# A change to a kernel

A Trainium2 kernel in Tile. Each change is traced through the code before it is run; then its result is given, and at the end why.

## The inputs

From the reference program:

~~~python
D_MODEL = 1024
BATCH = 1
SEQ = 256
DEPTH = 2
GRID_W = 64
CTX_LEN = 256
CHUNK = 128
CONV_W = 5
RMS_EPS = 1e-6
LN_EPS = 1e-5
ROPE_BASE = 10000.0
SSD_HEADS = 16
SSD_HEAD_DIM = 64
SSD_INNER = SSD_HEADS * SSD_HEAD_DIM
SSD_GROUPS = 4
SSD_STATE = 128
SSD_CONV_DIM = SSD_INNER + 2 * SSD_GROUPS * SSD_STATE
RET_HEADS = 4
RET_QK_DIM = 128
RET_V_DIM = 256
RET_QK = RET_HEADS * RET_QK_DIM
RET_V = RET_HEADS * RET_V_DIM
AB_IN_SIZES = (SSD_INNER, SSD_CONV_DIM, SSD_HEADS, RET_QK, RET_QK, RET_V, RET_V)
AB_IN = sum(AB_IN_SIZES)
AB_SPLITS = tuple(sum(AB_IN_SIZES[:i + 1]) for i in range(len(AB_IN_SIZES) - 1))
AB_OUT = SSD_INNER + RET_V
MLSTM_HEADS = 4
MLSTM_INNER = 2 * D_MODEL
MLSTM_HEAD_DIM = MLSTM_INNER // MLSTM_HEADS
QKV_BLOCK = 4
N_QKV_BLOCKS = MLSTM_INNER // QKV_BLOCK
N_GATES = 4 * MLSTM_HEADS
FFN_HIDDEN = -(-(8 * D_MODEL) // (3 * 256)) * 256
N_EVEN = (DEPTH + 1) // 2
N_ODD = DEPTH // 2
kernel_name = 'hybrid_ssd_retention_mlstm_dit'
~~~

The reference program's inputs, by name, type and shape:

~~~text
x: float32 [1, 256, 1024]
c: float32 [1, 1024]
ctx: float32 [1, 256, 1024]
c_ctx: float32 [1024]
ada_w: float32 [2, 1024, 6144]
ada_b: float32 [2, 6144]
norm_mix_w: float32 [2, 1024]
norm_ffn_w: float32 [2, 1024]
ffn_w1: float32 [2, 1024, 2816]
ffn_w3: float32 [2, 1024, 2816]
ffn_w2: float32 [2, 2816, 1024]
ab_in_w: float32 [1, 1024, 6160]
ab_conv_w: float32 [1, 5, 2048]
ab_conv_b: float32 [1, 2048]
ssd_dt_bias_f: float32 [1, 16]
ssd_dt_bias_b: float32 [1, 16]
ssd_a_log_f: float32 [1, 16]
ssd_a_log_b: float32 [1, 16]
ssd_d: float32 [1, 16]
ssd_norm_w: float32 [1, 1024]
ret_logit_f: float32 [1, 4]
ret_logit_b: float32 [1, 4]
ab_out_w: float32 [1, 2048, 1024]
ml_up_w: float32 [1, 1024, 4096]
ml_conv_w: float32 [1, 5, 2048]
ml_conv_b: float32 [1, 2048]
ml_wq: float32 [1, 512, 4, 4]
ml_wk: float32 [1, 512, 4, 4]
ml_wv: float32 [1, 512, 4, 4]
ml_gate_w: float32 [1, 6144, 16]
ml_gate_b: float32 [1, 16]
ml_norm_w: float32 [1, 2048]
ml_skip: float32 [1, 2048]
ml_down_w: float32 [1, 2048, 1024]
final_norm_w: float32 [1024]
~~~

## The kernel

This version passes the check below. Parts that the changes do not touch are left out, as marked.

~~~python
import math
from contextlib import ExitStack
import numpy as np
import concourse.bass as bass
from concourse import mybir
from concourse._compat import with_exitstack
F32 = mybir.dt.float32
F32R = mybir.dt.float32r
AF = mybir.ActivationFunctionType
ALU = mybir.AluOpType
AX = mybir.AxisListType
PSUM = bass.MemoryType.PSUM
DRAM = bass.MemoryType.DRAM
P = 128
D = 1024
KD = 8
T = 512
NCH = 4
# ... lines 19 to 21 left out
RMS_EPS = 1e-6
# ... lines 23 to 28 left out
def host_pack(i):
    a = {k: np.asarray(v) for k, v in i.items()}
    o = {}
    tok = np.concatenate([a["ctx"][0], a["x"][0]], axis=0)
    o["xt"] = np.ascontiguousarray(tok.T.reshape(KD, P, T).transpose(1, 0, 2)).reshape(P, KD * T)
    o["cvec"] = np.concatenate([a["c"][0], a["c_ctx"]])[None]
# ... lines 35 to 41 stand in the diff
    win = []
    s = lambda b, n: slice(b, b + n)
# ... lines 44 to 57 left out
    o["wdt"] = _mtile(w, s(3072, 16), all8)
# ... lines 59 to 87 left out
    cw = a["ab_conv_w"][0].reshape(5, 16, P).transpose(2, 1, 0).reshape(P, 80)
# ... lines 89 to 93 left out
    ], axis=1)
# ... lines 95 to 104 left out
        np.eye(P, dtype=np.float32), tri_u, tri_l,
        (j // 4 == n // 4).astype(np.float32),
    ], axis=1)
# ... lines 108 to 114 left out
        np.concatenate([cc, cc], axis=0), np.concatenate([-ss, ss], axis=0)], axis=1).astype(np.float32)
# ... lines 116 to 133 left out
RC = {"dtb": 0, "alog": 32, "ssdd": 64, "retl": 80, "gb": 88}
NROW = 104
# ... lines 136 to 146 stand in the diff
@with_exitstack
def tile_hybrid(ctx, tc, A, out, dbg=None):
    nc = tc.nc
    V, S, G, TE = nc.vector, nc.scalar, nc.gpsimd, nc.tensor
    sb = ctx.enter_context(tc.tile_pool(name="sb", bufs=1))
    psp = ctx.enter_context(tc.tile_pool(name="psp", bufs=1, space=PSUM))
    l0 = ExitStack()
    pool = [l0.enter_context(tc.tile_pool(name="l0", bufs=1))]
    dr = ctx.enter_context(tc.tile_pool(name="dr", bufs=1, space=DRAM))
    uid = [0]
    def nm(p):
        uid[0] += 1
        return f"{p}_{uid[0]}"
    def const(shape, name, dt=F32, scoped=False):
        return (pool[0] if scoped else sb).tile(list(shape), dt, tag=name, name=name, bufs=1)
# ... lines 162 to 168 stand in the diff
        return psp.tile(list(shape), F32, tag="mm", name=nm("mm"), bufs=4)
    def scps(shape=(P, 512)):
        return psp.tile(list(shape), F32, tag="sc", name=nm("sc"), bufs=4)
    def dump(name, ap):
        if dbg is not None and name in dbg:
            nc.sync.dma_start(out=dbg[name], in_=ap)
    def f32v(t):
        return t.bitcast(F32)
# ... lines 177 to 278 stand in the diff
            for m in range(lo, hi):
                r += [A["f13"][(l * KF + m) * 2], A["f13"][(l * KF + m) * 2 + 1]]
            r += [A["f2"][(l * 3 + pi) * 8 + m] for m in range(KD)]
# ... lines 282 to 289 stand in the diff
        for i, ((lh, ll), (rh, rl)) in enumerate(pairs):
            TE.matmul(o, lhsT=lh, rhs=rh, start=first and i == 0, stop=False)
            TE.matmul(o, lhsT=lh, rhs=rl, start=False, stop=False)
            TE.matmul(o, lhsT=ll, rhs=rh, start=False, stop=last and i == n - 1)
    def wk(w, k, n=P, o=0):
        return tuple(t[:, k * n + o:k * n + o + P] for t in w)
    def cols(hl, sl):
        return tuple(t[:, sl] for t in hl)
    def rstd_a(accs, t0, t1, scale, eps):
        n = t1 - t0
        p0 = scps()
        for t in range(n):
            for i, a in enumerate(accs):
                TE.matmul(p0[:, t:t + 1], lhsT=a[:, (t0 + t) * P:(t0 + t + 1) * P], rhs=ones[:, 0:1],
                          start=i == 0, stop=i == len(accs) - 1)
        r = sb.tile([P, 4], F32, tag="rstd", name=nm("rstd"), bufs=2)
        V.tensor_scalar(out=r[:, :n], in0=p0[:, :n], scalar1=scale, scalar2=eps, op0=ALU.mult, op1=ALU.add)
        tt(G, r[:, :n], r[:, :n], mhalf[:, :n], ALU.pow)
        return r
    def rstd_b(r, n):
        p1 = scps()
        for t in range(n):
            TE.matmul(p1[:, t * P:(t + 1) * P], lhsT=r[:, t:t + 1].to_broadcast([P, P]), rhs=ident,
                      start=True, stop=True)
        return p1
    class Acc:
        def __init__(self, eng):
            self.acc, self.eng, self.tail = s2("acc"), eng, {}
        def add(self, m, sl):
            if m == 0:
                S.activation(self.acc[:, sl], xt[:, m, sl], AF.Square)
                return
            t = s2("sq")
            S.activation(t[:, sl], xt[:, m, sl], AF.Square)
            if m < KD - 1:
                tt(self.eng, self.acc[:, sl], self.acc[:, sl], t[:, sl], ALU.add)
            else:
                self.tail[sl.start] = t
        def parts(self, sl):
            return [self.acc, self.tail[sl.start]]
# ... lines 330 to 343 left out
    def h_chunk(hk, k, rb, am, sh, sl):
        n = sl.stop - sl.start
        xn = s2("xn")
        tt(V, xn[:, sl], xt[:, k, sl], rb[:, :n], ALU.mult)
        if sl.start < 256:
            S.activation(xn[:, CT_], xn[:, CT_], AF.Identity, bias=sh[:, k, 1:2], scale=am[:, k, 1:2])
        if sl.stop > 256:
            V.tensor_scalar(out=xn[:, LT_], in0=xn[:, LT_], scalar1=am[:, k, 0:1], scalar2=sh[:, k, 0:1],
                            op0=ALU.mult, op1=ALU.add)
        H, L = hk(sl)
        S.copy(out=H, in_=xn[:, sl])
        tt(V, L, xn[:, sl], f32v(H), ALU.subtract)
    def log1p_exp_neg_abs(o, x, shape, tag):
        e, r = small(tag + "e", shape, 1), small(tag + "r", shape, 1)
        S.activation(e, x, AF.Abs)
        S.activation(e, e, AF.Exp, scale=-1.0)
        V.tensor_scalar(out=r, in0=e, scalar1=2.0, scalar2=None, op0=ALU.add)
        V.reciprocal(out=r, in_=r)
        tt(V, e, e, r, ALU.mult)
        tt(V, r, e, e, ALU.mult)
        V.tensor_scalar(out=o, in0=r, scalar1=1.0 / 15.0, scalar2=None, op0=ALU.mult)
        for c in (13, 11, 9, 7, 5, 3):
# ... lines 366 to 405 stand in the diff
    wdec = const([P, NCH, 2, 16], "wdec", scoped=True)
    aend = const([P, NCH, 2, 16], "aend", scoped=True)
    scr = dr.tile([NCH, 32, P], F32, tag="scr", name="scr")
# ... lines 409 to 414 stand in the diff
        dtt = small("dtt", [P, NCH, 32], 1)
        S.copy(out=dtt, in_=pdt2)
# ... lines 417 to 422 left out
        V.scalar_tensor_tensor(out=dtf, in0=dtx.rearrange("p a b c -> p (a b c)"), scalar=0.0, in1=dtf,
                               op0=ALU.max, op1=ALU.add)
        ea = small("ea", [P, 32], 1)
        S.activation(ea, rowp[:, RC["alog"]:RC["alog"] + 32], AF.Exp)
        la = small("la", [P, NCH, 32], 1)
# ... lines 428 to 433 stand in the diff
            TE.matmul(pcs[:, d], lhsT=tri, rhs=lav[:, d], start=True, stop=True)
        ptot = scps([P, NCH, 2, 16])
        TE.matmul(ptot, lhsT=ones, rhs=la.rearrange("p a (b c) -> p a b c", b=2), start=True, stop=True)
        V.tensor_copy(out=cs.rearrange("p a b c -> p b a c"), in_=pcs)
        S.activation(ecs, cs, AF.Exp)
        S.activation(aend, ptot, AF.Exp)
# ... lines 440 to 445 stand in the diff
        rows = s2("rows")
        V.tensor_copy(out=rows[0:32, :], in_=prow[0:32, :])
        nc.sync.dma_start(out=scr.rearrange("c h t -> h c t"),
# ... lines 449 to 460 stand in the diff
        V.memset(t[:, :, 258:260], 0.0)
    xpi = [0]
    def conv(psum, wname, bname, t):
        x = xp[xpi[0] % 2]
        xpi[0] += 1
        S.copy(out=x[:, :, 2:258], in_=psum.rearrange("p (a b) -> p a b", a=2))
        o = s2("conv", (P, 2, 256))
        S.activation(o, psum.rearrange("p (a b) -> p a b", a=2), AF.Identity, bias=pc(bname, t),
                     scale=pc(wname, t * 5 + 2))
        for k in (0, 1, 3, 4):
# ... lines 471 to 479 stand in the diff
        for sl in (CT_, LT_) if hs[0].packed else (ALL,):
            mm3(p[:, sl], [(wk(w, k), hs[k](sl)) for k in range(KD)])
        return p
    def projB(hs, evac):
        ws = [wnext(), wnext()]
# ... lines 485 to 509 left out
    comb = {}
    def ssd_decay(g):
        hsl = slice(4 * g, 4 * g + 4)
        for c in range(NCH):
# ... lines 514 to 523 left out
            m = s2("comb", (P, 4, P))
            tt(V, m, e[:, 0], e[:, 1], ALU.add)
            comb[(g, c)] = m
# ... lines 527 to 538 stand in the diff
        zs = s4("zs")
# ... lines 540 to 549 stand in the diff
            for c in range(2):
                for f, X in ((0, X0), (1, X1)):
                    TE.transpose(p[:, c, f * P:(f + 1) * P], X[:, (half * 2 + c) * P:(half * 2 + c + 1) * P], ident)
# ... lines 553 to 557 left out
        S.copy(out=btok, in_=pb)
# ... lines 559 to 562 left out
        S.copy(out=sT, in_=pS)
# ... lines 564 to 580 left out
        st = []
# ... lines 582 to 596 left out
        for c0, srcs in ((0, (((1, 0),), ((0, 0),))), (2, (((0, 1), (1, 2)), ((0, 2), (1, 1))))):
# ... lines 598 to 603 left out
            p2 = [scps([P, 2, 256]) for _ in range(nd)]
# ... lines 605 to 624 left out
        V.tensor_scalar(out=ss, in0=ss, scalar1=1.0 / 256.0, scalar2=RMS_EPS, op0=ALU.mult, op1=ALU.add)
# ... lines 626 to 628 left out
        yield
# ... lines 630 to 647 stand in the diff
        tt(G, raw, raw, rope[:, 0, :].unsqueeze(1).to_broadcast([P, 2, 256]), ALU.mult)
# ... lines 649 to 654 stand in the diff
        ready.update(qk=qk, vt=vt, gs=gs)
        projB(hs, lambda c, p: S.activation(gs[:, c, :], p, AF.Silu))
        ready["g"] = True
# ... lines 658 to 667 left out
        V.tensor_copy(out=dm[:, 2, 128:256], in_=ef[:, 128:256])
        V.tensor_copy(out=dm[:, 3, 0:128], in_=eb[:, 256:384])
        tt(G, dm[:, 3, 128:256], ef[:, 0:128], eb[:, 384:512], ALU.add)
        return dm
    def ret_scan(h, ready):
# ... lines 673 to 694 left out
        for st in range(2):
# ... lines 696 to 708 left out
        V.tensor_scalar(out=rs, in0=mv[:, :, 1], scalar1=LN_EPS, scalar2=None, op0=ALU.add)
# ... lines 710 to 720 left out
    def upd(m, p, gate, sl):
        for half, st in ((CT_, 1), (LT_, 0)):
            if sl.start <= half.start and half.stop <= sl.stop:
                o = half.start - sl.start
                V.scalar_tensor_tensor(out=xt[:, m, half], in0=p[:, o:o + 256], scalar=gate[:, m, st:st + 1],
                                       in1=xt[:, m, half], op0=ALU.mult, op1=ALU.add)
    class NormH:
        def __init__(self, acc, am, sh, packed=False):
            self.acc, self.am, self.sh, self.h, self.r, self.rb = acc, am, sh, h_alloc(packed), {}, {}
        def a(self, sl):
            self.r[sl.start] = rstd_a(self.acc.parts(sl), sl.start // P, sl.stop // P, 1.0 / D, RMS_EPS)
        def b(self, sl):
            self.rb[sl.start] = rstd_b(self.r[sl.start], (sl.stop - sl.start) // P)
        def chunk(self, k, sl):
            h_chunk(self.h[k], k, self.rb[sl.start], self.am, self.sh, sl)
    def tail_tiles(ws, act, gate, acc, nrm, ms):
# ... lines 737 to 743 left out
        for i, m in enumerate(ms):
            one(i, m, LT_)
            if i == 0:
                nrm.a(CT_)
            if i == 2:
# ... lines 749 to 763 stand in the diff
                    nrm.b(LT_)
                    for kk in range(KD):
                        nrm.chunk(kk, LT_)
        return ps
    def out_quarter(q):
        while any(q * 4 + k not in yT for k in range(4)):
            bg.step()
        for mp in range(4 if q < 3 else 2):
            w = wnext()
            for m2 in range(2):
                m = mp * 2 + m2
                p = mmps()
                mm3(p, [(wk(w, k, 256, m2 * P), yT[q * 4 + k]) for k in range(4)])
                upd(m, p, mod[0][2], ALL)
# ... lines 778 to 802 stand in the diff
        tt(V, u[:, :n], u[:, :n], p3, ALU.mult)
# ... lines 804 to 808 left out
        S.copy(out=H, in_=u[:, :n])
        tt(V, L, u[:, :n], f32v(H), ALU.subtract)
        return (H, L)
# ... lines 812 to 817 stand in the diff
                if m < 2:
                    p1, p3 = ps[2 * m], ps[2 * m + 1]
# ... lines 820 to 826 stand in the diff
                p = mmps()
                mm3(p, [(wk(w, k), us[k]) for k in range(nk)])
# ... lines 829 to 888 stand in the diff
    vts, ssb = [], []
    pS = {}
    def ml_post(t, p):
        xmH, xmL = s2x("xmH", dt=F32R), s2x("xmL", dt=F32R)
        xm, xc = conv(p, "mw", "mb", t)
        S.copy(out=xmH, in_=p)
# ... lines 895 to 898 left out
        S.copy(out=xcH, in_=xc)
# ... lines 900 to 906 left out
        S.copy(out=bH, in_=b[:, 0:2, :])
        tt(V, bL, b[:, 0:2, :], f32v(bH), ALU.subtract)
        return xm, (xmH, xmL), (xcH, xcL), b, bH, bL
# ... lines 910 to 916 stand in the diff
                      start=True, stop=True)
        S.copy(out=vts[h][:, :, f * P:(f + 1) * P], in_=pv)
        pk = mmps()
        mm3(pk, [((bH[:, 1, :], bL[:, 1, :]), xcp)])
        kH, kL = s2("kH", dt=F32R), s2("kL", dt=F32R)
        S.activation(kH, pk, AF.Copy, scale=512 ** -0.5)
        V.scalar_tensor_tensor(out=kL, in0=pk, scalar=512 ** -0.5, in1=f32v(kH), op0=ALU.mult, op1=ALU.subtract)
        pq = mmps([P, 256])
        mm3(pq, [((bH[:, 0, :], bL[:, 0, :]), cols(xcp, LT_))])
        qhl = s2("qhl", (P, 2, 256), F32R)
        S.copy(out=qhl[:, 0, :], in_=pq)
# ... lines 928 to 935 stand in the diff
        if f == 0:
            pS[h] = [scps() for _ in range(2)]
# ... lines 938 to 942 left out
        if f == 3:
            row = []
            for it in range(2):
                s = s2("S")
                S.copy(out=s, in_=pS[h][it])
# ... lines 948 to 956 stand in the diff
        if t >= 2:
            ml_scores(t - 2, *qkv.pop(t - 2))
    gates = small("gates", [P, NCH, 2, 2, 4], 1)
    bcum = small("bcum", [P, NCH, 2, 4], 1)
    scr2 = dr.tile([2, 4, T], F32, tag="scr2", name="scr2")
    def gate_chain():
        gsb = s2x("gsb")
        S.copy(out=gsb[0:32, :], in_=pgate[0:32, :])
# ... lines 965 to 969 left out
        S.copy(out=gt, in_=pg2)
        gv = gates.rearrange("p a b c d -> p a (b c d)")
# ... lines 972 to 975 left out
        V.tensor_copy(out=fg, in_=gates[:, :, :, 1, :])
        lf = small("lf", [P, NCH, 2, 4], 1)
        log1p_exp_neg_abs(lf, fg, [P, NCH, 2, 4], "lfl")
        lfl, fgl = lf.rearrange("p a b c -> p (a b c)"), fg.rearrange("p a b c -> p (a b c)")
# ... lines 980 to 992 stand in the diff
        pu = scps()
        for c in range(NCH):
            TE.transpose(pu[0:8, c * P:(c + 1) * P], ug[:, c].rearrange("p a b -> p (a b)"), ident)
        us = s2x("us")
# ... lines 997 to 1003 stand in the diff
        nc.sync.dma_start(out=mmask[i], in_=A["mmask"][:, i * T:(i + 1) * T])
    def ml_head(h):
        ur = [s2x("urow") for _ in range(2)]
# ... lines 1007 to 1009 left out
        for it in range(2):
            negm = small("negm", [P, 2], 2)
# ... lines 1012 to 1018 stand in the diff
                V.scalar_tensor_tensor(out=e, in0=e, scalar=1.0, in1=ssb[h][it], op0=ALU.mult, op1=ALU.mult,
                                       accum_out=den[:, d:d + 1])
                pm.append(e)
# ... lines 1022 to 1025 left out
            tt(V, rr, rr, den, ALU.max)
            V.reciprocal(out=rr, in_=rr)
# ... lines 1028 to 1035 stand in the diff
            for c in range(NCH):
                TE.transpose(pp[:, c, :], pms[it][:, c * P:(c + 1) * P], ident)
# ... lines 1038 to 1042 left out
        for it in range(2):
# ... lines 1044 to 1050 left out
            rs = small("rsm", [P, 1], 2)
            V.tensor_scalar(out=rs, in0=mv[:, 1:2], scalar1=LN_EPS, scalar2=None, op0=ALU.add)
            tt(G, rs, rs, mhalf[:, 0:1], ALU.pow)
# ... lines 1054 to 1060 stand in the diff
            for ff in range(2):
                f = f2 * 2 + ff
                for it in range(2):
                    TE.transpose(p[:, ff, it * P:(it + 1) * P], ys[it][:, f * P:(f + 1) * P], ident)
            for ff in range(2):
                t = h * 4 + f2 * 2 + ff
# ... lines 1067 to 1073 stand in the diff
                ml[t] = (hl[:, 0, :], hl[:, 1, :])
# ... lines 1075 to 1128 stand in the diff
        t = s2("hHL", (P, 2, 256), F32R)
        h2.append((t[:, 0, :], t[:, 1, :]))
    ws = [wnext(4 - i) for i in range(4)]
    rb = rstd_b(rstd_a(acc4.parts(LT_), 2, 4, 1.0 / D, RMS_EPS), 2)
    ps = [mmps([P, 256]) for _ in range(4)]
# ... lines 1134 to 1136 left out
        V.tensor_scalar(out=xn, in0=xn, scalar1=affn[1][:, k, 0:1], scalar2=mod[1][3][:, k, 0:1],
                        op0=ALU.mult, op1=ALU.add)
        S.copy(out=h2[k][0], in_=xn)
# ... lines 1140 to 1146 left out
        mm3(p, [(wk(w, k), h2[k]) for k in range(KD)])
        return p
    for pi, (lo, hi) in enumerate(FPARTS):
# ... lines 1150 to 1160 left out
    rb = rstd_b(rstd_a(acc5.parts(LT_), 2, 4, 1.0 / D, RMS_EPS), 2)
    for m in range(KD):
        o = s2("fin")[:, :256]
        V.scalar_tensor_tensor(out=o, in0=xt[:, m, LT_], scalar=pc("nfin", m), in1=rb[:, :256], op0=ALU.mult,
                               op1=ALU.mult)
# ... lines 1166 to 1182 left out
~~~

## The check

Each version is built for the chip and then run in the instruction-level simulator with its race detector on. The run must end, and the outputs must be finite and agree with the reference within bounds. A version can fail by a data race, a semaphore race, a deadlock, NaN or inf, wrong values, a read of memory that it has not written, or a refusal by the build. The simulator fills memory that was never written with NaN and refuses most reads of bytes that still belong to an earlier tile. Tile gives a tile its slot at its first write; tiles of one tag take their slots in the order in which the code first writes them, while other ready work may be reordered; a deadlock over slots is found when the kernel is built.

## Change 1, to the kernel above

~~~diff
--- before.py
+++ after.py
@@ -35,7 +35,11 @@
     ada = [a["ada_w"][l].T.reshape(48, P, D) for l in range(2)]
     ws = np.arange(48)
     first = np.stack([ws[:8], ws[8:16]], axis=1).reshape(-1)
-    o["ada0"] = np.ascontiguousarray(ada[0][np.concatenate([first, ws[16:]])])
+    o["ada0"] = ada[0][16:]
+    aw = a["ada_w"][0].reshape(KD, P, 6, KD, P)
+    o["adaf"] = np.ascontiguousarray(aw[:, :, :2].transpose(3, 1, 0, 2, 4)).reshape(KD, P, 2, 1024)
+    o["cfeat"] = np.ascontiguousarray(
+        np.stack([a["c"][0], a["c_ctx"]], axis=1).reshape(KD, P, 2).transpose(1, 0, 2)).reshape(P, 2 * KD)
     o["ada1"] = np.ascontiguousarray(ada[1][np.concatenate([first, ws[16:]])])
     w = a["ab_in_w"][0]
     all8 = range(8)
@@ -136,11 +140,12 @@
 class _Bg:
     def __init__(self):
         self.gens = []
-    def add(self, gen):
-        self.gens.append(gen)
+    def add(self, gen, first=False):
+        self.gens.insert(0 if first else len(self.gens), gen)
     def step(self, n=1):
         for _ in range(n):
-            self.gens = [g for g in self.gens if next(g, self) is not self]
+            gens, self.gens = self.gens, []
+            self.gens = [g for g in gens if next(g, self) is not self] + self.gens
     def drain(self):
         while self.gens:
             self.step()
@@ -162,7 +167,7 @@
     def s2(p="s2", shape=(P, 512), dt=F32):
         return sb.tile(list(shape), dt, tag="s2", name=nm(p), bufs=36)
     def s4(p, shape=(P, NCH, 256)):
-        return pool[0].tile(list(shape), F32, tag="s4", name=nm(p), bufs=7)
+        return pool[0].tile(list(shape), F32, tag="s4", name=nm(p), bufs=8)
     def small(p, shape, bufs=2, dt=F32):
         return pool[0].tile(list(shape), dt, tag="sm_" + p, name=nm(p), bufs=bufs)
     def mmps(shape=(P, 512)):
@@ -177,102 +182,130 @@
     def tt(eng, o, a, b, op):
         eng.tensor_tensor(out=o, in0=a, in1=b, op=op)
     bg = _Bg()
+    ctx.enter_context(tc.manual_schedule(engines={mybir.EngineType.SP}))
     CT_, LT_, ALL = slice(0, 256), slice(256, 512), slice(0, 512)
     prm = const([P, NPRM], "prm")
     rowp = const([P, NROW], "rowp")
     cst = const([P, 4 * P], "cst")
     xt = const([P, KD, T], "xt")
     cbc = const([P, 2, D], "cbc", scoped=True)
-    crow = s4("crow", (P, 1024))
-    for st in range(2):
-        nc.sync.dma_start(out=crow[32 * st:32 * st + 1, :], in_=A["cvec"][:, st * D:(st + 1) * D])
     xin = A["xt"].rearrange("p (a b) -> p a b", a=KD)
-    for k in range(0, KD, 2):
-        nc.sync.dma_start(out=xt[:, k:k + 2, :], in_=xin[:, k:k + 2, :])
-    nc.sync.dma_start(out=cst, in_=A["cst"])
-    nc.sync.dma_start(out=prm, in_=A["prm"])
-    nc.sync.dma_start(out=rowp, in_=A["rowp"][0].partition_broadcast(P))
+    cfeat = const([P, KD, 2], "cfeat", scoped=True)
+    nc.sync.dma_start(out=cfeat, in_=A["cfeat"].rearrange("p (a b) -> p a b", a=KD))
+    S.activation(cfeat, cfeat, AF.Silu)
     ident, triu, tril = cst[:, 0:128], cst[:, 128:256], cst[:, 256:384]
     bmask = cst[:, 384:512]
     ones = const([P, P], "ones")
     V.memset(ones, 1.0)
     mhalf = const([P, 4], "mhalf")
     V.memset(mhalf, -0.5)
-    for st in range(2):
-        pc_ = [scps() for _ in range(2)]
-        for h in range(2):
-            TE.matmul(pc_[h], lhsT=ones[32 * st:32 * st + 1, :], rhs=crow[32 * st:32 * st + 1, h * 512:(h + 1) * 512],
-                      start=True, stop=True)
-            S.activation(cbc[:, st, h * 512:(h + 1) * 512], pc_[h], AF.Silu)
     def pc(name, k, n=1):
         return prm[:, PC[name] + k:PC[name] + k + n]
     mod = [[const([P, KD, 2], f"mod{l}{c}") for c in range(6)] for l in range(2)]
     amix = [const([P, KD, 2], f"amix{l}") for l in range(2)]
     affn = [const([P, KD, 2], f"affn{l}") for l in range(2)]
     def ada_steps(l):
-        order = [(k % 2, k // 2) for k in range(16)] + [(c, k) for c in range(2, 6) for k in range(KD)]
+        order = [(k % 2, k // 2) for k in range(16)] if l == 1 else []
+        order += [(c, k) for c in range(2, 6) for k in range(KD)]
         for n, (c, k) in enumerate(order):
             streams = (0,) if (l == 1 and c >= 2) else (0, 1)
             raw = pool[0].tile([P, D], F32, tag="adaraw", name=nm("ada"), bufs=2)
             nc.sync.dma_start(out=raw, in_=A[f"ada{l}"][n])
             for st in streams:
-                acc = mod[l][c][:, k, st:st + 1]
-                if l == 0 and c < 2 and st == 1:
-                    pr = s4("adap", (P, D))
-                    tt(G, pr, raw, cbc[:, st, :], ALU.mult)
-                    S.activation(pr, pr, AF.Identity, accum_out=acc)
-                else:
-                    junk = pool[0].tile([P, D], mybir.dt.bfloat16, tag="adajunk", name=nm("junk"), bufs=1)
-                    V.scalar_tensor_tensor(out=junk, in0=raw, scalar=1.0, in1=cbc[:, st, :], op0=ALU.mult,
-                                           op1=ALU.mult, accum_out=acc)
+                junk = pool[0].tile([P, D], mybir.dt.bfloat16, tag="adajunk", name=nm("junk"), bufs=1)
+                V.scalar_tensor_tensor(out=junk, in0=raw, scalar=1.0, in1=cbc[:, st, :], op0=ALU.mult,
+                                       op1=ALU.mult, accum_out=mod[l][c][:, k, st:st + 1])
             if c < 2:
                 mod_fin(l, c, k, 1, len(streams))
             elif k == KD - 1:
                 mod_fin(l, c, 0, KD, len(streams))
             yield (c, k)
-    def mod_fin(l, c, k, n, ns):
+    def ada_load(k):
+        ts = []
+        for i in range(2):
+            t = s4("adaf", (P, 4, 256))
+            nc.sync.dma_start(out=t, in_=A["adaf"][k, :, i, :].rearrange("p (a b) -> p a b", a=4))
+            ts.append(t)
+        return ts
+    def ada_rows(ts):
+        p = scps()
+        for kk in range(KD):
+            TE.matmul(p[0:2, 0:256], lhsT=cfeat[:, kk, :], rhs=ts[kk // 4][:, kk % 4, :], start=kk == 0,
+                      stop=kk == KD - 1)
+        row = s2("arow")
+        S.copy(out=row[0:2, 0:256], in_=p[0:2, 0:256])
+        return p, row
+    def ada_cols(k, p, row):
+        for c in range(2):
+            TE.transpose(p[:, 256 + 2 * c:258 + 2 * c], row[0:2, c * P:(c + 1) * P], ident[0:2, 0:2])
+        for c in range(2):
+            mod_fin(0, c, k, 1, 2, p[:, 256 + 2 * c:258 + 2 * c].unsqueeze(1))
+    def cbc_make():
+        crow = s4("crow", (P, 1024))
+        for st in range(2):
+            nc.sync.dma_start(out=crow[32 * st:32 * st + 1, :], in_=A["cvec"][:, st * D:(st + 1) * D])
+        for st in range(2):
+            for h in range(2):
+                p = scps()
+                TE.matmul(p, lhsT=ones[32 * st:32 * st + 1, :], rhs=crow[32 * st:32 * st + 1, h * 512:(h + 1) * 512],
+                          start=True, stop=True)
+                S.activation(cbc[:, st, h * 512:(h + 1) * 512], p, AF.Silu)
+    def mod_fin(l, c, k, n, ns, src=None):
         m = mod[l][c][:, k:k + n, :ns]
         b = pc("adab", l * 48 + c * 8 + k, n).unsqueeze(2).to_broadcast([P, n, ns])
-        tt(V, m, m, b, ALU.add)
+        tt(V, m, m if src is None else src, b, ALU.add)
         if c in (1, 4):
             w = pc("nmix" if c == 1 else "nffn", l * 8 + k, n).unsqueeze(2).to_broadcast([P, n, ns])
             dst = (amix if c == 1 else affn)[l][:, k:k + n, :ns]
             V.scalar_tensor_tensor(out=dst, in0=m, scalar=1.0, in1=w, op0=ALU.add, op1=ALU.mult)
-    adagen = [None]
-    adadone = [0]
-    def ada(n=1, upto=99):
-        while n > 0 and adagen[0] is not None and adadone[0] < upto:
-            n -= 1
-            if next(adagen[0], None) is None:
-                adagen[0] = None
+    def ada_all():
+        yield from ada_steps(0)
+        yield from ada_steps(1)
+    adagen = ada_all()
+    adadone, adaquota = [0], [0.0]
+    def ada(n, upto=80):
+        adaquota[0] = min(adaquota[0] + n, upto)
+        while adadone[0] + 1 <= adaquota[0]:
+            next(adagen, None)
             adadone[0] += 1
     plan = []
     wready = []
     wpos = [0]
-    def wprep():
+    wraws = []
+    def wload():
         if wpos[0] >= len(plan):
             return
-        ap = plan[wpos[0]]
+        raw = sb.tile([P, 1024], F32, tag="wraw", name=nm("wraw"), bufs=3)
+        nc.sync.dma_start(out=raw, in_=plan[wpos[0]])
         wpos[0] += 1
-        raw = sb.tile([P, 1024], F32, tag="wraw", name=nm("wraw"), bufs=3)
-        nc.sync.dma_start(out=raw, in_=ap)
+        wraws.append(raw)
+    def wprep():
+        if not wraws:
+            wload()
+        if not wraws:
+            return
+        raw = wraws.pop(0)
         H = sb.tile([P, 1024], F32R, tag="wH", name=nm("wH"), bufs=4)
         L = sb.tile([P, 1024], F32R, tag="wL", name=nm("wL"), bufs=4)
         S.copy(out=H, in_=raw)
         tt(V, L, raw, f32v(H), ALU.subtract)
         wready.append((H, L))
     def wnext(ahead=3):
-        while len(wready) < ahead and wpos[0] < len(plan):
+        while len(wready) < ahead and (wraws or wpos[0] < len(plan)):
             wprep()
+        while len(wraws) < 2 and wpos[0] < len(plan):
+            wload()
         return wready.pop(0)
-    UNITS = [("G", 0), ("G", 1), ("G", 2), ("O", 0), ("G", 3), ("R", 0), ("O", 1), ("R", 1), ("R", 2), ("R", 3),
-             ("O", 2), ("O", 3)]
+    UNITS = [("R", 0), ("R", 1), ("G", 0), ("O", 2), ("G", 1), ("R", 2), ("O", 0), ("G", 2), ("G", 3), ("R", 3),
+             ("O", 1), ("O", 3)]
+    DECAY = {("O", 2): 1, ("R", 2): 2, ("G", 2): 3}
+    plan += [A["win"][24 + k] for k in (0, 1, 6, 7)]
     for kind, n in UNITS:
         if kind == "O":
             plan += [A["wout"][n * 4 + k] for k in range(4)]
         else:
             b = (n if kind == "G" else 4 + n) * 6
-            plan += [A["win"][b + k] for k in range(6)]
+            plan += [A["win"][b + k] for k in range(2 if kind == "R" and n < 2 else 0, 6)]
     def plan_ffn(l):
         r = []
         for pi, (lo, hi) in enumerate(FPARTS):
@@ -282,8 +315,7 @@
         return r
     plan += plan_ffn(0)
     plan += [A["wup"][m] for m in range(32)]
-    plan += [A["wdn"][q * 4 + mp] for q in range(4) for mp in range(2)]
-    plan += [A["wdn"][q * 4 + mp] for mp in range(2, 4) for q in range(4)]
+    plan += [A["wdn"][n] for n in range(16)]
     plan += plan_ffn(1)
     def mm3(o, pairs, first=True, last=True):
         n = len(pairs)
@@ -366,40 +398,57 @@
             V.scalar_tensor_tensor(out=o, in0=o, scalar=1.0 / c, in1=r, op0=ALU.add, op1=ALU.mult)
         V.scalar_tensor_tensor(out=o, in0=o, scalar=1.0, in1=e, op0=ALU.add, op1=ALU.mult)
         V.tensor_scalar(out=o, in0=o, scalar1=2.0, scalar2=None, op0=ALU.mult)
+    ridx = const([P, 2, T], "ridx", scoped=True)
+    rope = const([P, 2, 256], "rope", scoped=True)
+    lg = const([P, 8], "lg", scoped=True)
+    at = [ada_load(0), ada_load(1)]
+    for k in range(0, KD, 2):
+        nc.sync.dma_start(out=xt[:, k:k + 2, :], in_=xin[:, k:k + 2, :])
+    nc.sync.dma_start(out=cst, in_=A["cst"])
+    nc.sync.dma_start(out=prm, in_=A["prm"])
+    ars = [ada_rows(at.pop(0)) for _ in range(2)]
     accs = Acc(V)
     for m in range(KD):
         accs.add(m, ALL)
-    adagen[0] = ada_steps(0)
-    ada(2)
-    rb = rstd_b(rstd_a(accs.parts(ALL), 0, 4, 1.0 / D, RMS_EPS), 4)
     wdt_raw = const([P, KD, 16], "wdt_raw", scoped=True)
     nc.sync.dma_start(out=wdt_raw, in_=A["wdt"].rearrange("p (a b) -> p a b", a=KD))
+    nc.sync.dma_start(out=rowp, in_=A["rowp"][0].partition_broadcast(P))
+    ra = rstd_a(accs.parts(ALL), 0, 4, 1.0 / D, RMS_EPS)
+    rb = rstd_b(ra, 4)
+    ada_cols(0, *ars[0])
+    ada_cols(1, *ars[1])
     wdt = const([P, KD, 32], "wdt", F32R, scoped=True)
     S.copy(out=wdt[:, :, 0:16], in_=wdt_raw)
     tt(V, wdt[:, :, 16:32], wdt_raw, f32v(wdt)[:, :, 0:16], ALU.subtract)
+    rl = rowp[:, RC["retl"]:RC["retl"] + 8]
+    log1p_exp_neg_abs(lg, rl, [P, 8], "lgl")
+    V.scalar_tensor_tensor(out=lg, in0=rl, scalar=0.0, in1=lg, op0=ALU.min, op1=ALU.subtract)
     hs = h_alloc()
     w4, p4 = [], [mmps() for _ in range(4)]
     pdt = scps()
     for k in range(KD):
-        h_chunk(hs[k], k, rb, amix[0], mod[0][0], ALL)
         if k < 4:
             wprep()
             w4.append(wready.pop(0))
-        ada(2, 16)
-        for j in range(min(k, 4) if k < 4 else 4):
-            pass
-        if k >= 3:
-            for kk in (range(4) if k == 3 else (k,)):
-                TE.matmul(pdt[0:32, :], lhsT=wdt[:, kk, :], rhs=hs[kk](ALL)[0], start=kk == 0, stop=False)
-                TE.matmul(pdt[0:16, :], lhsT=wdt[:, kk, 0:16], rhs=hs[kk](ALL)[1], start=False, stop=kk == KD - 1)
-                for j in range(4):
-                    mm3(p4[j], [(wk(w4[j], kk), hs[kk](ALL))], kk == 0, kk == KD - 1)
+        elif k < 7:
+            wload()
+        if k + 2 < KD:
+            at.append(ada_load(k + 2))
+        h_chunk(hs[k], k, rb, amix[0], mod[0][0], ALL)
+        if k + 2 < KD:
+            ar = ada_rows(at.pop(0))
+        TE.matmul(pdt[0:32, :], lhsT=wdt[:, k, :], rhs=hs[k](ALL)[0], start=k == 0, stop=False)
+        TE.matmul(pdt[0:16, :], lhsT=wdt[:, k, 0:16], rhs=hs[k](ALL)[1], start=False, stop=k == KD - 1)
+        for j, w in enumerate(w4):
+            for kk in range(k + 1) if j == k else (k,):
+                mm3(p4[j], [(wk(w, kk), hs[kk](ALL))], kk == 0, kk == KD - 1)
+        if k + 2 < KD:
+            ada_cols(k + 2, *ar)
+    nc.sync.dma_start(out=rope, in_=A["rope"].rearrange("p (a b) -> p a b", a=2))
+    nc.sync.dma_start(out=ridx, in_=A["ridx"].rearrange("p (a b) -> p a b", a=2))
     if dbg is not None and "h0" in dbg:
         for k in range(KD):
             nc.sync.dma_start(out=dbg["h0"][k], in_=f32v(hs[k](ALL)[0]))
-    ridx = const([P, 2, T], "ridx", scoped=True)
-    rope = const([P, 2, 256], "rope", scoped=True)
-    lg = const([P, 8], "lg", scoped=True)
     dt = const([P, NCH, 2, 16], "dt", scoped=True)
     cs = const([P, NCH, 2, 16], "cs", scoped=True)
     ecs = const([P, NCH, 2, 16], "ecs", scoped=True)
@@ -409,6 +458,8 @@
     def dt_chain():
         dts = s2("dts")
         S.copy(out=dts[0:32, :], in_=pdt[0:32, :])
+        cbc_make()
+        yield
         pdt2 = scps([P, NCH, 32])
         for c in range(NCH):
             TE.transpose(pdt2[:, c, :], dts[0:32, c * P:(c + 1) * P], ident[0:32, 0:32])
@@ -428,6 +479,7 @@
         V.scalar_tensor_tensor(out=la, in0=dt.rearrange("p a b c -> p a (b c)"), scalar=-1.0,
                                in1=ea.unsqueeze(1).to_broadcast([P, NCH, 32]), op0=ALU.mult, op1=ALU.mult)
         yield
+        yield
         pcs = scps([P, 2, NCH, 16])
         lav = la.rearrange("p a (b c) -> p b a c", b=2)
         for d, tri in ((0, triu), (1, tril)):
@@ -440,6 +492,7 @@
         tt(V, wdec, ptot, cs, ALU.subtract)
         S.activation(wdec, wdec, AF.Exp)
         tt(V, wdec, wdec, dt, ALU.mult)
+        yield
         prow = scps()
         for c in range(NCH):
             TE.transpose(prow[0:32, c * P:(c + 1) * P], cs[:, c].rearrange("p a b -> p (a b)"), ident)
@@ -449,12 +502,7 @@
                           in_=rows[0:32, :].rearrange("p (c t) -> p c t", c=NCH))
         dump("dt", dt.rearrange("p a b c -> p (a b c)"))
         dump("cs", cs.rearrange("p a b c -> p (a b c)"))
-        yield
-        nc.sync.dma_start(out=ridx, in_=A["ridx"].rearrange("p (a b) -> p a b", a=2))
-        nc.sync.dma_start(out=rope, in_=A["rope"].rearrange("p (a b) -> p a b", a=2))
-        rl = rowp[:, RC["retl"]:RC["retl"] + 8]
-        log1p_exp_neg_abs(lg, rl, [P, 8], "lgl")
-        V.scalar_tensor_tensor(out=lg, in0=rl, scalar=0.0, in1=lg, op0=ALU.min, op1=ALU.subtract)
+        bg.add(ssd_decay(0))
     xp = [const([P, 2, 260], f"xp{i}") for i in range(2)]
     for t in xp:
         V.memset(t[:, :, 0:2], 0.0)
@@ -471,9 +519,10 @@
             V.scalar_tensor_tensor(out=o, in0=x[:, :, k:k + 256], scalar=pc(wname, t * 5 + k), in1=o,
                                    op0=ALU.mult, op1=ALU.add)
         return x, o
+    rate = [0.0]
     def slot():
         bg.step()
-        ada(1, 40)
+        ada(rate[0], 24)
     def projA(hs):
         w = wnext()
         p = mmps()
@@ -527,12 +576,9 @@
             yield
             yield
     def ssd_proj(g):
-        if g + 1 < 4:
-            bg.add(ssd_decay(g + 1))
         fs = []
-        for n, t in enumerate((8 + g, 12 + g, 2 * g, 2 * g + 1)):
-            p = p4[n] if g == 0 else projA(hs)
-            _, o = conv(p, "cw", "cb", t)
+        for t in (8 + g, 12 + g, 2 * g, 2 * g + 1):
+            _, o = conv(projA(hs), "cw", "cb", t)
             S.activation(o, o, AF.Silu)
             fs.append(o.rearrange("p a b -> p (a b)"))
             slot()
@@ -540,10 +586,12 @@
         def ev(c, p):
             S.activation(zs[:, c, :], p, AF.Silu)
         projB(hs, ev)
-        bg.add(ssd_scan(g, fs, zs))
+        bg.add(ssd_scan(g, fs, zs), True)
     def ssd_scan(g, fs, zs):
         BT, CT, X0, X1 = fs
         hsl = slice(4 * g, 4 * g + 4)
+        while (g, 3) not in comb:
+            yield
         xtok = s4("xtok")
         for half in range(2):
             p = scps([P, 2, 256])
@@ -630,18 +678,15 @@
         yield
         to_feat(y, (2 * g, 2 * g + 1), (pc("ssdn", 2 * g), pc("ssdn", 2 * g + 1)))
         yield
-    def ret_proj(h):
-        ready = {}
-        bg.add(ret_scan(h, ready))
+    def ret_qk(ps):
         qk = []
         raw = s2("qkraw", (P, 2, 256))
         for n, sc in ((0, 1.0), (1, 128 ** -0.5)):
-            p = projA(hs)
+            p = ps[n]()
             t = s2("qT")
             S.activation(t[:, CT_], p[:, CT_], AF.Copy, scale=sc)
             S.activation(raw[:, n, :], p[:, LT_], AF.Copy, scale=sc)
             qk.append(t)
-            slot()
         sw = s2("qksw", (P, 2, 256))
         nc.sync.dma_start(out=sw[0:64], in_=raw[64:128])
         nc.sync.dma_start(out=sw[64:128], in_=raw[0:64])
@@ -649,6 +694,15 @@
         tt(V, sw, sw, rope[:, 1, :].unsqueeze(1).to_broadcast([P, 2, 256]), ALU.mult)
         for n in range(2):
             tt(V, qk[n][:, LT_], raw[:, n, :], sw[:, n, :], ALU.add)
+        return qk
+    def ret_proj(h, pre=None):
+        ready = {}
+        bg.add(ret_scan(h, ready), True)
+        def pa():
+            p = projA(hs)
+            slot()
+            return p
+        qk = ret_qk((pa, pa)) if pre is None else pre
         vt = s4("vt")
         gs = s4("gs")
         projB(hs, lambda c, p: S.copy(out=vt[:, c, :], in_=p))
@@ -749,15 +803,15 @@
                 nrm.b(CT_)
         for k in range(KD):
             nrm.chunk(k, CT_)
-    def head_tiles(nrm, n, extra=None):
+            if k < 2:
+                wprep()
+    def head_tiles(nrm, n):
         ws = [wnext(4) for _ in range(n)]
         ps = [mmps() for _ in range(n)]
         for sl in (CT_, LT_):
             for k in range(KD):
                 for w, p in zip(ws, ps):
                     mm3(p[:, sl], [(wk(w, k), nrm.h[k](sl))], k == 0, k == KD - 1)
-                if extra is not None:
-                    next(extra, None)
                 if sl is CT_ and k == 2:
                     nrm.a(LT_)
                 if sl is CT_ and k == 5:
@@ -778,25 +832,60 @@
                 if q == 3:
                     acc2.add(m, ALL)
                 slot()
+    pre = [ret_qk((lambda: p4[2 * h], lambda: p4[2 * h + 1])) for h in range(2)]
     bg.add(dt_chain())
-    bg.step(2)
-    bg.add(ssd_decay(0))
     for kind, n in UNITS:
+        rate[0] = 0.4
+        if (kind, n) in DECAY:
+            bg.add(ssd_decay(DECAY[(kind, n)]))
         if (kind, n) == ("O", 3):
             bg.drain()
             acc2 = Acc(G)
         if kind == "G":
             ssd_proj(n)
         elif kind == "R":
-            ret_proj(n)
+            ret_proj(n, pre[n] if n < 2 else None)
         else:
             out_quarter(n)
-    ada(99, 40)
+    ada(99, 24)
     nrm = NormH(acc2, affn[0], mod[0][3])
     w2 = [wnext(), wnext()]
     tail_tiles([[wk(w2[i // 2], k, 256, (i % 2) * P) for k in range(4)] for i in range(4)],
                [yT[12 + k] for k in range(4)], mod[0][2], acc2, nrm, range(4, 8))
     dump("x1", xt.rearrange("p a b -> p (a b)"))
+    def s2x(p, shape=(P, 512), dt=F32):
+        return pool[0].tile(list(shape), dt, tag="s2x", name=nm(p), bufs=10)
+    bm4 = bmask.rearrange("p (a b) -> p a b", b=4).unsqueeze(1).to_broadcast([P, 3, 32, 4])
+    bdc = s2("bdc", (P, 16, 6, 4))
+    ghl = []
+    def build_bd(t, tr):
+        o = small("bd", [P, 3, P], 2)
+        tt(G, o.rearrange("p a (b c) -> p a b c", c=4),
+           bdc[:, t, 3 * tr:3 * tr + 3, :].unsqueeze(2).to_broadcast([P, 3, 32, 4]), bm4, ALU.mult)
+        return o
+    def gate_fold():
+        ada(99, 80)
+        l0.close()
+        pool[0] = ctx.enter_context(tc.tile_pool(name="l1", bufs=1))
+        nc.sync.dma_start(out=bdc, in_=A["bd"].rearrange("p (a b c) -> p a b c", a=16, b=6))
+        gws = [s2x("gw", (P, 24, 16)) for _ in range(2)]
+        for i in range(2):
+            nc.sync.dma_start(out=gws[i], in_=A["gw"].rearrange("p (a b) -> p a b", a=48)[:, i * 24:(i + 1) * 24, :])
+        g = pool[0].tile([P, 2, 16, 32], F32R, tag="ghl", name="ghl", bufs=1)
+        ghl.append(g)
+        yield
+        gfold = s2x("gfold", (P, 2, 16, 16))
+        pg = scps([P, 2, 16, 16])
+        for t in range(16):
+            b = build_bd(t, 1)
+            gq, gk, gv = (gws[i // 24][:, i % 24, :] for i in (t, 16 + t, 32 + t))
+            TE.matmul(pg[:, 0, t, :], lhsT=b[:, 0, :], rhs=gq, start=True, stop=False)
+            TE.matmul(pg[:, 0, t, :], lhsT=b[:, 1, :], rhs=gk, start=False, stop=True)
+            TE.matmul(pg[:, 1, t, :], lhsT=b[:, 2, :], rhs=gv, start=True, stop=True)
+            yield
+        S.copy(out=gfold, in_=pg)
+        S.copy(out=g[:, :, :, 0:16], in_=gfold)
+        tt(V, g[:, :, :, 16:32], gfold, f32v(g)[:, :, :, 0:16], ALU.subtract)
     def ffn_act(p1, p3, n, lat_only):
         u = s2("u")
         S.activation(u[:, :n], p1, AF.Silu)
@@ -812,6 +901,13 @@
     def ffn0(nrm, acc_next, nrm_next):
         ps = head_tiles(nrm, 4)
         h2 = nrm.h
+        fold = gate_fold()
+        def step(pi):
+            if pi < 2:
+                ada(1.75, 80)
+            else:
+                for _ in range(2):
+                    next(fold, None)
         for pi, (lo, hi) in enumerate(FPARTS):
             us = []
             for m in range(lo, hi):
@@ -820,7 +916,7 @@
                 else:
                     p1, p3 = projA(h2), projA(h2)
                 us.append(ffn_act(p1, p3, 512, False))
-                ada(2)
+                step(pi)
             nk = hi - lo
             for m in range(KD if pi < 2 else 4):
                 w = wnext()
@@ -829,60 +925,17 @@
                 upd(m, p, mod[0][5], ALL)
                 if pi == 2:
                     acc_next.add(m, ALL)
-                ada()
+                step(pi)
+        for _ in fold:
+            pass
         ws = [wnext(4 - i) for i in range(4)]
         nn = nrm_next()
         tail_tiles([[wk(w, k) for k in range(nk)] for w in ws], us, mod[0][5], acc_next, nn, range(4, 8))
         return nn
-    adagen.append(None)
-    ada1 = ada_steps(1)
-    rest0 = adagen[0]
-    def chain_ada():
-        while True:
-            r = next(rest0, None)
-            if r is None:
-                break
-            yield r
-        yield from ada1
-    adagen[0] = chain_ada()
-    adadone[0] = 0
     acc3 = Acc(G)
-    nrm1 = ffn0(nrm, acc3, lambda: (ada(99), NormH(acc3, amix[1], mod[1][0], True))[1])
+    nrm1 = ffn0(nrm, acc3, lambda: NormH(acc3, amix[1], mod[1][0], True))
     dump("x2", xt.rearrange("p a b -> p (a b)"))
-    l0.close()
-    l1 = ctx.enter_context(tc.tile_pool(name="l1", bufs=1))
-    pool[0] = l1
-    def s2x(p, shape=(P, 512), dt=F32):
-        return l1.tile(list(shape), dt, tag="s2x", name=nm(p), bufs=10)
-    bdc = s2("bdc", (P, 16, 6, 4))
-    nc.sync.dma_start(out=bdc, in_=A["bd"].rearrange("p (a b c) -> p a b c", a=16, b=6))
-    gws = [s2x("gw", (P, 24, 16)) for _ in range(2)]
-    for i in range(2):
-        nc.sync.dma_start(out=gws[i], in_=A["gw"].rearrange("p (a b) -> p a b", a=48)[:, i * 24:(i + 1) * 24, :])
-    bm4 = bmask.rearrange("p (a b) -> p a b", b=4).unsqueeze(1).to_broadcast([P, 3, 32, 4])
-    def build_bd(t, tr):
-        o = small("bd", [P, 3, P], 2)
-        tt(G, o.rearrange("p a (b c) -> p a b c", c=4),
-           bdc[:, t, 3 * tr:3 * tr + 3, :].unsqueeze(2).to_broadcast([P, 3, 32, 4]), bm4, ALU.mult)
-        return o
-    ghl = l1.tile([P, 2, 16, 32], F32R, tag="ghl", name="ghl", bufs=1)
-    def gate_fold():
-        gfold = s2x("gfold", (P, 2, 16, 16))
-        pg = scps([P, 2, 16, 16])
-        for t in range(16):
-            b = build_bd(t, 1)
-            gq, gk, gv = (gws[i // 24][:, i % 24, :] for i in (t, 16 + t, 32 + t))
-            TE.matmul(pg[:, 0, t, :], lhsT=b[:, 0, :], rhs=gq, start=True, stop=False)
-            TE.matmul(pg[:, 0, t, :], lhsT=b[:, 1, :], rhs=gk, start=False, stop=True)
-            TE.matmul(pg[:, 1, t, :], lhsT=b[:, 2, :], rhs=gv, start=True, stop=True)
-            yield
-        S.copy(out=gfold, in_=pg)
-        S.copy(out=ghl[:, :, :, 0:16], in_=gfold)
-        tt(V, ghl[:, :, :, 16:32], gfold, f32v(ghl)[:, :, :, 0:16], ALU.subtract)
-    fold = gate_fold()
-    p2 = head_tiles(nrm1, 2, fold)
-    for _ in fold:
-        pass
+    p2 = head_tiles(nrm1, 2)
     hs1 = nrm1.h
     pgate = scps()
     xcl = [None] * 8
@@ -910,7 +963,7 @@
     def ml_qkv(t, xm, xmp, xcp, b, bH, bL):
         h, f = divmod(t, 4)
         if f == 0:
-            vts.append(l1.tile([P, NCH, 512], F32, tag="v8", name=nm("v8"), bufs=4))
+            vts.append(pool[0].tile([P, NCH, 512], F32, tag="v8", name=nm("v8"), bufs=4))
         pv = mmps([P, NCH, P])
         for c in range(NCH):
             TE.matmul(pv[:, c, :], lhsT=xm[:, c // 2, 2 + (c % 2) * P:2 + (c % 2 + 1) * P], rhs=b[:, 2, :],
@@ -928,8 +981,8 @@
         tt(V, qhl[:, 1, :], pq, f32v(qhl)[:, 0, :], ALU.subtract)
         for n, (xh, xl) in enumerate((xmp, xcp)):
             s = 1 - n
-            TE.matmul(pgate[0:32, :], lhsT=ghl[:, s, t, :], rhs=xh, start=t == 0 and n == 0, stop=False)
-            TE.matmul(pgate[0:16, :], lhsT=ghl[:, s, t, 0:16], rhs=xl, start=False, stop=t == 15 and n == 1)
+            TE.matmul(pgate[0:32, :], lhsT=ghl[0][:, s, t, :], rhs=xh, start=t == 0 and n == 0, stop=False)
+            TE.matmul(pgate[0:16, :], lhsT=ghl[0][:, s, t, 0:16], rhs=xl, start=False, stop=t == 15 and n == 1)
         return qhl, (kH, kL)
     def ml_scores(t, qhl, kp):
         h, f = divmod(t, 4)
@@ -948,9 +1001,10 @@
                 row.append(s)
             ssb.append(row)
     post, qkv = {}, {}
+    p2 += [projA(hs1) for _ in range(2)]
     for t in range(18):
         if t < 16:
-            p = p2[t] if t < 2 else projA(hs1)
+            p = p2[t] if t < 4 else projA(hs1)
             post[t] = ml_post(t, p)
         if 1 <= t <= 16:
             qkv[t - 1] = ml_qkv(t - 1, *post.pop(t - 1))
@@ -980,13 +1034,19 @@
         V.scalar_tensor_tensor(out=lfl, in0=fgl, scalar=0.0, in1=lfl, op0=ALU.min, op1=ALU.subtract)
         yield
         yield
-        pbc = scps([P, NCH, 2, 4])
-        for d, (tri, order) in enumerate(((triu, (0, 1, 2, 3)), (tril, (1, 0, 3, 2)))):
-            for n, c in enumerate(order):
-                for m in range(n + 1):
-                    TE.matmul(pbc[:, c, d, :], lhsT=tri if m == n else ones, rhs=lf[:, order[m], d, :],
-                              start=m == 0, stop=m == n)
-        S.copy(out=bcum, in_=pbc)
+        pbc = scps([P, 2, 2, NCH, 4])
+        lfd = lf.rearrange("p a b c -> p b a c")
+        for d, tri in enumerate((triu, tril)):
+            TE.matmul(pbc[:, 0, d], lhsT=tri, rhs=lfd[:, d], start=True, stop=True)
+        TE.matmul(pbc[:, 1], lhsT=ones, rhs=lfd, start=True, stop=True)
+        tot = small("tot", [P, 2, NCH, 4], 1)
+        S.copy(out=tot, in_=pbc[:, 1])
+        V.tensor_copy(out=bcum.rearrange("p a b c -> p b a c"), in_=pbc[:, 0])
+        for d, order in enumerate(((0, 1, 2, 3), (1, 0, 3, 2))):
+            for n in (1, 2):
+                tt(V, tot[:, d, order[n], :], tot[:, d, order[n], :], tot[:, d, order[n - 1], :], ALU.add)
+            for n in (1, 2, 3):
+                tt(V, bcum[:, order[n], d, :], bcum[:, order[n], d, :], tot[:, d, order[n - 1], :], ALU.add)
         ug = small("ug", [P, NCH, 2, 4], 1)
         tt(V, ug, gates[:, :, :, 0, :], bcum, ALU.subtract)
         yield
@@ -997,7 +1057,7 @@
         S.copy(out=us[0:8, :], in_=pu[0:8, :])
         nc.sync.dma_start(out=scr2.rearrange("a b c -> (a b) c"), in_=us[0:8, :])
         yield
-    zl = [None] * 8
+    zl = [xt[:, t, CT_] if t < 8 else None for t in range(16)]
     ml = {}
     mmask = [s2x("mmask") for _ in range(4)]
     for i in range(4):
@@ -1012,7 +1072,7 @@
             den = small("den", [P, 2], 2)
             pm = []
             for d in range(2):
-                e = s2("earg")
+                e = s2x("earg")
                 V.tensor_tensor_reduce(out=e, in0=ur[d], in1=mmask[it * 2 + d], scale=-1.0, scalar=0.0,
                                        op0=ALU.add, op1=ALU.min, accum_out=negm[:, d:d + 1])
                 S.activation(e, e, AF.Exp, bias=negm[:, d:d + 1], scale=-1.0)
@@ -1028,8 +1088,7 @@
             V.tensor_scalar(out=pm[0], in0=pm[0], scalar1=rr[:, 0:1], scalar2=None, op0=ALU.mult)
             V.scalar_tensor_tensor(out=pm[1], in0=pm[1], scalar=rr[:, 1:2], in1=pm[0], op0=ALU.mult, op1=ALU.add)
             pms.append(pm[1])
-            yield
-            yield
+        yield
         pts = []
         for it in range(2):
             pp = scps([P, NCH, P])
@@ -1054,7 +1113,6 @@
             y = s2("ymt")
             V.tensor_scalar(out=y, in0=py, scalar1=mv[:, 0:1], scalar2=rs, op0=ALU.subtract, op1=ALU.mult)
             ys.append(y)
-            yield
         yield
         for f2 in range(2):
             p = scps([P, 2, 256])
@@ -1067,7 +1125,7 @@
                 yo = s2("yo")[:, 0:256]
                 V.scalar_tensor_tensor(out=yo, in0=p[:, ff, :], scalar=pc("mln", t), in1=xcl[t // 2][:, t % 2, :],
                                        op0=ALU.mult, op1=ALU.add)
-                tt(V, yo, yo, zl[t // 2][:, t % 2, :], ALU.mult)
+                tt(V, yo, yo, zl[t], ALU.mult)
                 hl = s2("yHL", (P, 2, 256), F32R)
                 S.copy(out=hl[:, 0, :], in_=yo)
                 tt(G, hl[:, 1, :], yo, f32v(hl)[:, 0, :], ALU.subtract)
@@ -1075,54 +1133,54 @@
         yield
     hl1 = [hp(LT_) for hp in hs1]
     chain = gate_chain()
-    def ml_heads():
-        for _ in chain:
-            yield
-        for h in range(4):
-            run.append(ml_head(h))
-            yield
-            yield
-            yield
-            yield
-    run = []
-    def step_heads():
-        live = [g for g in run if next(g, bg) is not bg]
-        run[:] = live
-    starter = ml_heads()
-    started = [True]
-    def hstep():
-        step_heads()
-        if started[0] and next(starter, bg) is bg:
-            started[0] = False
-    for t in range(16):
+    run = [ml_head(h) for h in range(4)]
+    ps = []
+    def stage(h):
+        next(run[h], None)
+    def ztile(t):
         w = wnext()
         p = mmps([P, 256])
         mm3(p, [(wk(w, k), hl1[k]) for k in range(KD)])
-        if t % 2 == 0:
-            zl[t // 2] = s2("zl", (P, 2, 256))
-        S.activation(zl[t // 2][:, t % 2, :], p, AF.Silu)
-        hstep()
-    acc4 = Acc(G)
-    ps = [mmps([P, 256]) for _ in range(4)]
-    for q in range(4):
-        while (q * 4 + 3) not in ml:
-            hstep()
-        for mp in range(2):
+        if t >= 8 and t % 2 == 0:
+            z2 = s2("zl", (P, 2, 256))
+            zp.append(z2)
+            zl[t], zl[t + 1] = z2[:, 0, :], z2[:, 1, :]
+        S.copy(out=zl[t], in_=p)
+    zp = [xt[:, 0:4, CT_], xt[:, 4:8, CT_]]
+    def zsilu():
+        for z in zp:
+            S.activation(z, z, AF.Silu)
+        zp.clear()
+    def down(q, mps=range(4)):
+        for mp in mps:
+            if q == 0:
+                ps.append(mmps([P, 2, 256]))
             w = wnext()
             for m2 in range(2):
-                mm3(ps[mp * 2 + m2], [(wk(w, k, 256, m2 * P), ml[q * 4 + k]) for k in range(4)], q == 0, q == 3)
-            hstep()
-    for m in range(4):
-        upd(m, ps[m], mod[1][2], LT_)
-        acc4.add(m, LT_)
-    for mp in range(2):
-        ws = [wnext(4 - i) for i in range(4)]
-        for m2 in range(2):
-            m = 4 + mp * 2 + m2
-            p = mmps([P, 256])
-            mm3(p, [(wk(ws[k // 4], k % 4, 256, m2 * P), ml[k]) for k in range(16)])
-            upd(m, p, mod[1][2], LT_)
-            acc4.add(m, LT_)
+                mm3(ps[mp][:, m2, :], [(wk(w, k, 256, m2 * P), ml[q * 4 + k]) for k in range(4)], q == 0 and m2 == 0,
+                    q == 3 and m2 == 1)
+            for m2 in range(2 if q == 3 else 0):
+                upd(mp * 2 + m2, ps[mp][:, m2, :], mod[1][2], LT_)
+                acc4.add(mp * 2 + m2, LT_)
+    acc4 = Acc(G)
+    after = {5: (0,), 7: (0,), 8: (0,), 9: (1,), 11: (0,), 12: (1,), 13: (1,), 14: (2,), 15: (1,)}
+    for t in range(16):
+        ztile(t)
+        next(chain, None)
+        for h in after.get(t, ()):
+            stage(h)
+        if t in (7, 15):
+            zsilu()
+    down(0)
+    for h in (2, 2, 3):
+        stage(h)
+    down(1)
+    for h in (2, 3, 3):
+        stage(h)
+    down(2, range(3))
+    stage(3)
+    down(2, range(3, 4))
+    down(3)
     dump("x3", xt.rearrange("p a b -> p (a b)"))
     h2 = []
     for k in range(KD):
~~~

### Trace

1. Hunks in order.
   - host: `ada0` shrinks to 32 rows; new `adaf`, `cfeat`.
   - `_Bg`: insert-first, re-entrant `step`.
   - `s4` goes 7 to 8 buffers.
   - SP in manual order; the layer-0 c<2 modulation moves to TensorE (`ada_rows`, `ada_cols`); `cbc` is built later.
   - `wload` splits from `wprep`; UNITS and `plan` are reordered.
   - The startup loop is rewritten; `rope`, `ridx`, `lg` move up; `dt_chain` gains yields.
   - R0 and R1 take `pre`; `slot` uses `rate`; `tail_tiles` preps two weights.
   - `gate_fold` moves into `ffn0` with `l0.close()`; `pbc` is recomputed.
   - `zl` uses `xt[:, t, CT_]`; `earg` moves to `s2x`; `down` packs two groups per bank.

2. Layout of `adaf`. `aw` is (kin, p, c, kout, pout); `transpose(3, 1, 0, 2, 4)` gives (kout, p, kin, c, pout), and 8·2·128 = 2·1024, so `[k, :, i, :]` viewed as 4×256 holds kin = 4i + kk%4, columns c·128+pout. `ts[kk // 4][:, kk % 4, :]` matches. `cfeat` is [p, kin, stream] with stream 0 = c, as in `cvec`. `ada0` row n is 16+n, and the order (c from 2, k) gives 16+(c−2)·8+k. Indices agree.

3. PSUM in `ada_rows`/`ada_cols`. `p[0:2, 0:256]` accumulates to its stop, `row` is copied out, then two transposes write columns 256:260. The Trainium skill says a `first_mm` write clears bits over the bank but not data, and nothing accumulates there afterwards. `row[0:2, 128]` transposes to [128, 2]; `mod_fin` takes it from PSUM with an SBUF bias: one PSUM input, legal. `cst` and `prm` are loaded before the transposes and `mod_fin`.

4. Could the `sc` slots (4) lock at startup? `ars` holds 2, `rstd_a` 1, `rstd_b` 1: exactly 4, and `ada_cols` frees two before `pdt`. In the loop rb, pdt and one row bank are live. `s4` holds at most 6 loads of 8. No lock.

5. Startup loop. Trip k=0 appends w4[0], and j=0=k runs kk=0. Trip k=3 runs kk 0..3 for j=3 and kk=3 for the others. Trip 7 runs kk=7 with stop. Each p4[j] gets kk=0..7 once. Does `h_chunk(k)` have its modulation? k=0,1 come from `ars`; k≥2 from `ada_cols(k)` at trip k−2. Yes. The plan's first four entries are 24, 25, 30, 31: q and k of R0 and R1; the units then take 2..5.

6. `cbc` before its readers: `slot` runs `bg.step()` before `ada`, and the first step of `dt_chain` calls `cbc_make`. Written first. In `step`, the comprehension is evaluated before `+ self.gens`, so a generator added inside a step (`ssd_decay(0)`) survives. `ssd_scan` waits for `(g, 3)`; every decay is queued by its unit or earlier (1 at O2, 2 at R2, 3 at G2). Quarters: O2 needs yT 8..11 (R0, R1), O0 needs G0, G1, O1 needs G2, G3. All precede.

7. Is `mod[0][2]` finished before O2's `upd`? It needs 8 ada steps, so 20 slots at 0.4. `ssd_proj` shows 4; the rest lie in five `projB` calls whose body is left out. Four slots per call give 24 and 9 steps; two would give 14 and 5. Undecided on the page. The others: `ada(99, 24)` closes c=2..4; in part 0 of `ffn0`, six or more calls at 1.75 reach at least 34 ≥ 32, so c=5 precedes its `upd`.

8. SP in program order: does an earlier load wait on something that needs a later load? In `head_tiles(nrm, 4)`, the fifth wH copy waits for matmuls of `ws[0]`, and a wraw load behind it stalls SP. Those matmuls need only chunks of `xt`, norm banks and modulation already traced; no later DMA. `tail_tiles` preps come after the printed uses of the old weights. `wraws` is popped in order, so plan order holds. No cycle.

9. `l0.close()` inside `gate_fold`: `ada(99, 80)` precedes it, and 32+48 = 80 steps, so `cbc` and `adaraw` have no reader afterwards. Later `step(2)` calls only the fold. Its 17 yields are covered by the drain loop. `ghl` is filled before `ml_qkv`.

10. `down`: `start` only at q=0, m2=0; m2=1 finds its bits cleared and overwrites, then accumulates: the Trainium skill's first idiom, disjoint columns. Both `upd` follow the m2=1 stop. Four `mm` banks are held; the old code likewise held four while heads ran, so heads do not use `mm`. The `wdn` plan order q·4+mp equals the consumption order, including the split of q=2.

11. `zl` in `xt[:, t, CT_]`: the last printed readers of the ctx half are the layer-1 chunks; later norms and `upd` use LT_. `zsilu` at t=7 precedes head 0's final stage (t=8 or 11) and head 1's; heads 2 and 3 finish after t=15. Each head is staged four times before its `down`. Printed yields in `ml_head` number three, so one left-out yield fits exactly. The chain gets six steps before head 0's first stage and has four printed yields, leaving room for two more.

12. `s2x` with `earg`: mmask 4, urow 2, earg 4 = 10 of 10, and the next head's urow comes after the previous pms are transposed. It fits.

13. `pbc`: per-chunk prefix plus totals. For d=0, tot[1]=t0+t1, tot[2] adds t2, and bcum[n] gains tot[n−1]. For d=1 the order (1, 0, 3, 2) does the same. Right.

14. `s2` and `s4` pressure around O2 and G3: hs takes 16 of 36, with yT, comb and fs near the limit; scans progress at every slot, but their bodies are left out. The l0 growth is 4 KiB plus 64 B, and its total cannot be formed.

15. Weighing: every printed path closes. What remains is the ada count before O2, a slot deadlock in the reordered units, and space. The riskiest new access is `zl` in `xt`, closed by `zsilu` at t=7 and the LT_-only later reads. The forecast is a pass.

Verdict before the run: it passes the check (chance of passing: 70 in 100).

### Result

The version passed the check.

## Why change 1 passed

A near version read memory that it had not written, or went out of bounds:

~~~text
RuntimeError: Attempt to read data for sbuf tensor zl_1759_10014 (id: 1422) accessed memory that's potentially conflicting with
  - kL_1657_9430 (line 168, id: 1344)
~~~

From that version to this one:

~~~diff
--- before.py
+++ after.py
@@ -1170,5 +1170,5 @@
         for h in after.get(t, ()):
             stage(h)
-        if t in (8, 15):
+        if t in (7, 15):
             zsilu()
     down(0)
~~~

The place most likely to break is the deferred SiLU over `zp`. `zsilu` runs `S.activation(z, z, AF.Silu)` on each whole entry, so every byte of an entry must be written first. `ztile` appends a pair tile when the even `t` arrives (`z2 = s2("zl", (P, 2, 256))`, `zp.append(z2)`), but each call writes only one half of it: `S.copy(out=zl[t], in_=p)`.

In the passing version, `if t in (7, 15):` fires at t=7, when `zp` holds only the two `xt` entries, and `xt[:, 0:8, CT_]` has been written by t=0..7. At t=15 it holds four pairs, 8/9 to 14/15, all complete.

The near version had `if t in (8, 15):`. At t=8 the pair for 8/9 is already in `zp`, while `z2[:, 1, :]` waits for t=9. Those bytes, in a reused `s2` slot, still belonged to `kL`, which is what the message says: a read of `zl_1759_10014` conflicting with `kL_1657_9430`. The deciding rule, that most reads of bytes still owned by an earlier tile are refused, is the simulator's; that message shows it for this read. By the code, `zp.clear()` would also have left `zl[9]` without its SiLU (not run).

On a chip. No chip run of this version is shown, and a pass in the simulator leaves that open.

The trace in hindsight. The pass was reached, but step 11 looked only at the earlier readers of the ctx half and at when the heads run and read `zl`. It never asked whether every `zp` entry is fully written when `zsilu` reads it, which is what separates t=7 from t=8.

One step is false. Step 4: "`s4` holds at most 6 loads of 8"; `at` never holds more than two loads, four tiles, and what bounds prefetch is the eight slots, not six.

Step 7's slot count, step 11's yield count in `ml_head` and step 14's `s2` load rest on left-out lines. The pass settles that `mod[0][2]` was ready for O2, that the reordered units do not lock, and that the space fits.

To carry over. When an elementwise pass is deferred over a list of tiles filled in pieces, check at each flush that every listed tile is fully written, especially where the flush falls on the trip that appends a new one.
